# A change to a kernel

A Trainium2 kernel in raw Bass. Each change is traced through the code before it is run; then its result is given, and at the end why.

## The inputs

From the reference program:

~~~python
D_MODEL = 1024
BATCH = 1
SEQ = 1024
DEPTH = 1
CHUNK = 64
HEAD_DIM = 64
D_MIX = D_MODEL
ROPE_THETA = 10000.0
NORM_EPS = 1e-6
SUBLN_EPS = 1e-5
NEG_INF = -1e30
SWA_WIDTH = D_MIX // 2
SWA_HEADS = SWA_WIDTH // HEAD_DIM
SWA_KV_HEADS = 2
SWA_GROUP = SWA_HEADS // SWA_KV_HEADS
SWA_WINDOW = 128
SWA_WINDOW_CHUNKS = SWA_WINDOW // CHUNK
DIFF_WIDTH = D_MIX - SWA_WIDTH
DIFF_HEADS = DIFF_WIDTH // (2 * HEAD_DIM)
Q_BLOCK = 128
Q_A = SWA_HEADS * HEAD_DIM
K_A = SWA_KV_HEADS * HEAD_DIM
V_A = SWA_KV_HEADS * HEAD_DIM
G_A = SWA_WIDTH
Q_B = DIFF_HEADS * 2 * HEAD_DIM
K_B = DIFF_HEADS * 2 * HEAD_DIM
V_B = DIFF_HEADS * 2 * HEAD_DIM
G_B = DIFF_WIDTH
IN_COLS = [Q_A, K_A, V_A, G_A, Q_B, K_B, V_B, G_B]
SPLITS = [int(v) for v in np.cumsum(IN_COLS)[:-1]]
D_IN = int(sum(IN_COLS))
kernel_name = "hymba_swa_sink_diffattn_gated_trunk"
_drawn_inputs = setup_inputs
def setup_inputs(seed: int = 0) -> dict:
    key = jax.random.key(seed)
    ks = jax.random.split(key, 12)
    f32 = jnp.float32
    x = jax.random.normal(ks[0], (BATCH, SEQ, D_MODEL), f32)
    norm_w = 1.0 + 0.02 * jax.random.normal(ks[1], (DEPTH, D_MODEL), f32)
    w_in = jax.random.normal(ks[2], (DEPTH, D_MODEL, D_IN), f32) * D_MODEL ** -0.5
    sinks = 0.5 * jax.random.normal(ks[3], (DEPTH, SWA_HEADS), f32)
    lambda_q1 = 0.1 * jax.random.normal(ks[4], (DEPTH, HEAD_DIM), f32)
    lambda_k1 = 0.1 * jax.random.normal(ks[5], (DEPTH, HEAD_DIM), f32)
    lambda_q2 = 0.1 * jax.random.normal(ks[6], (DEPTH, HEAD_DIM), f32)
    lambda_k2 = 0.1 * jax.random.normal(ks[7], (DEPTH, HEAD_DIM), f32)
    subln_w = 1.0 + 0.02 * jax.random.normal(ks[8], (DEPTH, 2 * HEAD_DIM), f32)
    w_o = jax.random.normal(ks[9], (DEPTH, D_MIX, D_MODEL), f32) * D_MIX ** -0.5
    final_norm_w = 1.0 + 0.02 * jax.random.normal(ks[10], (D_MODEL,), f32)
    return {"x": x, "norm_w": norm_w, "w_in": w_in, "sinks": sinks,
            "lambda_q1": lambda_q1, "lambda_k1": lambda_k1,
            "lambda_q2": lambda_q2, "lambda_k2": lambda_k2,
            "subln_w": subln_w, "w_o": w_o, "final_norm_w": final_norm_w}
def setup_inputs(seed=0):
    import zlib
    import numpy as np
    out = dict(_drawn_inputs(seed))
    spreads = {}
    factors = {'norm_w': 3.843,
     'sinks': 64.0,
     'lambda_k1': 5.688,
     'lambda_q2': 6.038,
     'subln_w': 25.096,
     'final_norm_w': 8.493}
    for name, (base, spread) in spreads.items():
        noise = np.random.default_rng([zlib.crc32(name.encode()), seed]).standard_normal(out[name].shape)
        drawn = base * np.exp(spread * noise) if base else spread * noise
        out[name] = __import__('jax').numpy.asarray(drawn.astype(out[name].dtype))
    for name, factor in factors.items():
        out[name] = (out[name] * factor).astype(out[name].dtype)
    return out
~~~

## The kernel

This version passes the check below. Parts that the changes do not touch are left out, as marked.

~~~python
from contextlib import ExitStack
import numpy as np
import concourse.bass as bass
from concourse import mybir
F32 = mybir.dt.float32
F32R = mybir.dt.float32r
ALU = mybir.AluOpType
ACT = mybir.ActivationFunctionType
AX_X = mybir.AxisListType.X
P = 128
S = 1024
D = 1024
HD = 64
KD = D // P
NS = S // P
HALF = 512
NEG = -1e30
CHUNK = 64
NB = 4
SCALE = HD ** -0.5
LAMBDA_INIT = 0.8 - 0.6
NORM_EPS = 1e-6
SUBLN_EPS = 1e-5
QA, KA, VA, GA, QB, KB, VB, GB = 0, 512, 640, 768, 1280, 1792, 2304, 2816
def weight_tiles():
    tiles = [("kb", 0), ("qb", 0), ("vb", 0)]
    for h, beside in zip(range(1, NB), (("va", 0), ("gb", 0), ("gb", 1))):
        tiles += [("kb", h), ("vb", h), ("qb", h), beside]
    tiles += [("qa", t) for t in range(4)] + [("ka", 0), ("gb", 2), ("gb", 3)] + [("ga", t) for t in range(4)]
    return tiles
TILES = weight_tiles()
NT = len(TILES)
STACKED = ("qb", "kb")
PROLOGUE = 4
WA = NB * NS
COLUMNS = {"qa": QA, "ka": KA, "va": VA, "ga": GA, "qb": QB, "kb": KB, "vb": VB, "gb": GB}
def make_plan():
    plan, waiting, unstacked, loads = [], [], [], []
    def project(half, a=0, b=3 * KD):
        plan.append(("proj", half, a, b))
    def evacuate(half):
        for n in loads:
            plan.append(("load", n + 2))
        loads.clear()
        plan.append(("copy", half))
        if half[1] == 1 and half[0] + 2 < NT:
            plan.append(("split", half[0] + 2))
            loads.append(half[0] + 2)
        waiting.append(half)
    def place(keep=0):
        while len(waiting) > keep:
            half = waiting.pop(0)
            plan.append(("place", half))
            if TILES[half[0]][0] in STACKED:
                unstacked.append(half)
    def stack():
        plan.extend(("stack", half) for half in unstacked)
        unstacked.clear()
    def settle(keep=0):
        place(keep)
        stack()
    def attend(w, ahead):
        for v in ahead[:-1]:
            plan.extend(("scores", v, m) for m in range(2) if v < WA or m == v % 2)
            plan.append(("softmax", v))
        for v in ahead[-1:]:
            plan.extend(("scores", v, m) for m in range(2) if v < WA or m == v % 2)
            plan.extend([("softmax", v)] if v < WA else [("values", w), ("softmax", v)])
        if w is not None and (not ahead or ahead[-1] < WA):
            plan.append(("values", w))
# ... lines 71 to 87 left out
        if half == (2, 0):
            attend(None, [0])
    settle()
    fills = []
    for h in range(1, NB):
        n = 3 + 4 * (h - 1)
        fills += [[x] for x in ((n, 0), (n, 1), (n + 1, 0), (n + 1, 1), (n + 2, 0), (n + 3, 0), (n + 2, 1), (n + 3, 1))]
    n = 3 + 4 * (NB - 1)
    fills += [[(n + t, 0), (n + t, 1)] for t in range(4)]
    fills += [[(t, h)] for t in range(n + 4, NT) for h in range(2)]
    steps = WA + 2 * NS
    fills += [[] for _ in range(steps - len(fills))]
    windowed_gates = 0
    for w in range(steps):
        fill = fills[w]
        if fill:
            project(fill[0])
            evacuate(fill[0])
        plan += [("turns", w)]
        stack()
        attend(w, [v for v in ([w + 1] if w < WA - 1 else [w + 1, w + 2] if w == WA - 1 else [w + 2]) if v < steps])
        place()
        if len(fill) == 2:
            project(fill[1])
            evacuate(fill[1])
            stack()
            place()
        if not fill and w >= WA:
            done = sum(st[0] == "split" for st in plan)
            for n in range(done, min(done + 2, NT + KD)):
                plan += [("split", n), ("load", n + 2)]
            ready = (w - WA + 1) // 2
            plan += [("gate", i) for i in range(windowed_gates, min(windowed_gates + 2, ready))]
            windowed_gates = min(windowed_gates + 2, ready)
    plan += [("gate", i) for i in range(windowed_gates, NS)]
    done = sum(st[0] == "split" for st in plan)
    for n in range(done, NT + KD):
        plan += [("split", n), ("load", n + 2)]
    plan += [("msplit", 0), ("msplit", 1)]
    for i in range(NS):
        plan += [("out", i), ("result", i)]
        plan += [("msplit", i + 2)] if i + 2 < NS else []
    return plan
PLAN = make_plan()
def build(nc, x, norm_w, w_in, sinks, lq1, lk1, lq2, lk2, subln_w, w_o, final_w, cos_t, sin_t, out):
    x_rows = x.rearrange("b (i p) d -> p (b i) d", p=P)
    out_rows = out.rearrange("b (i p) d -> p (b i) d", p=P)
    w_cols = w_in.rearrange("l (k p) c -> p (l k) c", p=P)
    with ExitStack() as ctx:
        def keep(name, shape, dt=F32):
            return ctx.enter_context(nc.sbuf_tensor(name, shape, dt))
        ident = keep("ident", [P, P])
        w_raw = keep("w_raw", [P, 2, KD, P])
# ... lines 141 to 162 left out
        with ExitStack() as early:
            def first(name, shape, dt=F32):
                return early.enter_context(nc.sbuf_tensor(name, shape, dt))
# ... lines 166 to 175 left out
            xT_hi = first("xT_hi", [P, KD, S], F32R)
            xT_lo = first("xT_lo", [P, KD, S], F32R)
        with ExitStack() as tail:
            def last_of(name, shape, dt=F32):
                return tail.enter_context(nc.sbuf_tensor(name, shape, dt))
            ka = last_of("ka", [P, 2, S])
            mixA = last_of("mixA", [P, 4, S])
            gA = last_of("gA", [P, 4, S])
            mix_hi = last_of("mix_hi", [P, 2, KD, P], F32R)
            mix_lo = last_of("mix_lo", [P, 2, KD, P], F32R)
            x_again = last_of("x_again", [P, 2, D])
            y = last_of("y", [P, 2, D])
            res = last_of("res", [P, 2, D])
            fin_w = last_of("fin_w", [P, D])
            unused = last_of("unused", [P, D])
            wo_hi = last_of("wo_hi", [P, KD, D], F32R)
            wo_lo = last_of("wo_lo", [P, KD, D], F32R)
        x_in = o_b[:].rearrange("p h i e -> p (h i e)").rearrange("p (b d) -> p b d", d=D)
        mixB = o_b[:].rearrange("p h i e -> p h (i e)")
        norm_row = at[:, 1, :]
        at_a = at[:].rearrange("p b (h k) -> p b h k", h=4)
        pr_a = pr[:].rearrange("p b (h k) -> p b h k", h=4)
        def psum(name, shape):
            return ctx.enter_context(nc.psum_tensor(name, shape, F32))
        pS = psum("pS", [P, 2, 1024])
        pT = psum("pT", [P, 2, HALF])
# ... lines 202 to 204 left out
        def sem(name):
            return ctx.enter_context(nc.semaphore(name))
# ... lines 207 to 215 left out
        x_norm = sem("x_norm")
        turn_ok = sem("turn_ok")
        turn_act = sem("turn_act")
        turn_dve = sem("turn_dve")
        xhi_ok = sem("xhi_ok")
        w_in_s = [sem(f"w_in{b}") for b in range(2)]
        w_hi_ok = sem("w_hi_ok")
        w_lo_ok = sem("w_lo_ok")
        proj_ok = sem("proj_ok")
        copy_ok = sem("copy_ok")
        gate_ok = sem("gate_ok")
        swap_s = [sem(f"swap{b}") for b in range(2)]
        rope_mul = sem("rope_mul")
# ... lines 229 to 233 left out
        scores_ok = [sem(f"scores_ok{m}") for m in range(2)]
        max_ok = [sem(f"max_ok{m}") for m in range(2)]
        exp_ok = [sem(f"exp_ok{m}") for m in range(2)]
        esink_ok = sem("esink_ok")
        at_ok = sem("at_ok")
        av_ok = sem("av_ok")
# ... lines 240 to 244 left out
        mhi_ok = sem("mhi_ok")
        mlo_ok = sem("mlo_ok")
        out_ok = sem("out_ok")
        y_ok = sem("y_ok")
# ... lines 249 to 253 left out
        stored = [sem(f"stored{b}") for b in range(2)]
        dve_chain = sem("dve_chain")
        pool_chain = sem("pool_chain")
        projs = [st[1] for st in PLAN if st[0] == "copy"]
        kind_of = [TILES[t][0] for t, _ in projs]
        number = {ph: n for n, ph in enumerate(projs)}
        n_attention = max(n for n, ph in enumerate(projs) if PLAN.index(("copy", ph)) < PLAN.index(("values", WA + 2 * NS - 1)))
        def count(n, kinds):
            return sum(k in kinds for k in kind_of[:n])
        ROTARY, VALUE, GATE = ("qa", "ka", "qb", "kb"), ("va", "vb"), ("ga", "gb")
        def bank_no(n):
            return n % 4 if n < PROLOGUE or n > n_attention else 4
        def bank(n):
            b = bank_no(n)
            return pP[:, :] if b == 4 else pS[:, b // 2, (b % 2) * HALF:(b % 2 + 1) * HALF]
        turns = []
        for st in PLAN:
            if st[0] == "xturn":
# ... lines 272 to 281 left out
        att_turns = [t for t in turns if t[0] == "a"]
        att_no = {t: n for n, t in enumerate(att_turns)}
        def turns_of(w):
            return [t for t in att_turns if t[1] == w]
        def turns_read(n, kinds):
            return sum(t[0] in kinds for t in turns[:n + 1])
        def wait_bank_free(pe, n):
            earlier = [j for j in range(n) if bank_no(j) == bank_no(n)]
            if earlier:
                pe.wait_ge(copy_ok, earlier[-1] + 1)
                if kind_of[earlier[-1]] in GATE:
                    pe.wait_ge(gate_ok, count(earlier[-1] + 1, GATE))
            if n > n_attention:
                pe.wait_ge(exp_ok[bank_no(n) // 2], WA + NS)
        def wait_stage_free(eng, n):
            if n < 2:
                return
            if kind_of[n - 2] == "gb":
                eng.wait_ge(turn_dve, turns_read(turn_no[("o", projs[n - 2])], ("x", "o")))
            elif kind_of[n - 2] == "ga":
                eng.wait_ge(gate_ok, count(n - 1, GATE))
            elif kind_of[n - 2] in VALUE:
                eng.wait_ge(turn_ok, turn_no[("v", projs[n - 2])] + 1)
            elif kind_of[n - 2] in STACKED:
                eng.wait_ge(stack_s[n % 2], stacked(n - 2))
            else:
                eng.wait_ge(rope_ok, count(n - 1, ROTARY))
        def swaps(n):
            return 64 * sum(kind_of[j] in ROTARY for j in range(n % 2, n + 1, 2))
        def stacked(n):
            return 16 * sum({"kb": 4, "qb": 8}.get(kind_of[j], 0) for j in range(n % 2, n + 1, 2))
        def tile_done(kind, j, half=1):
            return number[(TILES.index((kind, j)), half)] + 1
        def o_visit(w):
            return w // 4 if w < WA else NS + w - WA
        def visit(w):
            return w if w < WA else WA + (w - WA) // 2
        def o_stat(stat, v):
            return stat[:, 2 + v // 2, 4 * (v % 2):4 * (v % 2) + 4]
        def columns_a(i):
            return (P, P) if i == 0 else (CHUNK, P + CHUNK)
        block = ctx.enter_context(nc.Block())
        @block.sync
        def _(sp):
            def load_w(n):
                if n >= NT + KD:
                    return
                if n >= 2:
                    sp.wait_ge(w_hi_ok, n - 1)
                    sp.wait_ge(w_lo_ok, n - 1)
                b = n % 2
                if n >= NT:
                    e = n - NT
                    dst = w_raw[:, b].rearrange("p k c -> p (k c)")
                    for g in range(2):
                        r = g * 4 * HD + e * HD if e < 4 else e * P + g * HD
                        sp.dma_start(dst[g * HD:(g + 1) * HD], w_o[0, r:r + HD, :]).then_inc(w_in_s[b], 16)
                    return
                kind, j = TILES[n]
                for g in range(2):
                    if kind in ("qa", "ga"):
                        c = COLUMNS[kind] + g * 4 * HD + j * HD
                        sp.dma_start(w_raw[:, b, :, g * HD:(g + 1) * HD], w_cols[:, :, c:c + HD]).then_inc(w_in_s[b], 16)
                    else:
                        c = COLUMNS[kind] + j * P
                        k = slice(g * KD // 2, (g + 1) * KD // 2)
                        sp.dma_start(w_raw[:, b, k, :], w_cols[:, k, c:c + P]).then_inc(w_in_s[b], 16)
            sp.dma_start(x_in[:, 0, :], x_rows[:, 0, :]).then_inc(x_in_s[0], 16)
            sp.dma_start(norm_row, norm_w[0:1, :].broadcast_to([P, D])).then_inc(norm_in, 16)
            for b in range(1, 4):
                sp.dma_start(x_in[:, b, :], x_rows[:, b, :]).then_inc(x_in_s[b], 16)
            load_w(0)
            load_w(1)
            for dst, src in ((lam_in[:, 0], lq1[0:1, :].broadcast_to([P, HD])),
# ... lines 356 to 359 left out
                             (sink[:], sinks[0:1, :].broadcast_to([P, 8]))):
                sp.dma_start(dst, src).then_inc(const_in, 16)
            sp.dma_start(cos[:], cos_t).then_inc(table_in, 16)
            sp.dma_start(sin[:], sin_t).then_inc(table_in, 16)
# ... lines 364 to 416 left out
        def _(pe):
            def turn(t, blocks):
                n = turn_no[t]
                if n >= 2 and turns[n - 2][0] in ("x", "o"):
                    pe.wait_ge(turn_dve, turns_read(n - 2, ("x", "o")))
                elif n >= 2:
                    pe.wait_ge(turn_act, turns_read(n - 2, ("a", "v")))
                for k, src in enumerate(blocks):
                    tr = pe.transpose(pT[:, n % 2, k * P:(k + 1) * P], src, ident[:])
                tr.then_inc(turn_ok, 1)
            pe.wait_ge(const_ok, 1)
            for st in PLAN:
# ... lines 429 to 482 left out
                        pe.wait_ge(rope_ok, count(tile_done("ka", 0), ROTARY))
# ... lines 484 to 499 left out
                if st[0] == "values":
# ... lines 501 to 503 left out
                    for t in turns_of(w):
                        pe.wait_ge(turn_act, turns_read(turn_no[t], ("a", "v")))
                        src = aT[:, att_no[t] % 2, :]
                        if w < WA:
                            h, i = w // NS, w % NS
                            if i in (0, 4) and t[2] == 0:
                                v = ("v", (TILES.index(("vb", h)), i // 4))
                                pe.wait_ge(turn_act, turns_read(turn_no[v], ("a", "v")))
                            for k in range(4 * t[2], min(4 * t[2] + 4, i + 1)):
                                mm = pe.matmul(pO[:, (i % 4) * P:(i % 4 + 1) * P], src[:, (k % 4) * P:(k % 4 + 1) * P],
                                               vb[:, h % 2, k, :], start=(k == 0), stop=(k == i))
                        else:
                            i = (w - WA) // 2
                            if i == 0:
                                v = ("v", (TILES.index(("va", 0)), 1))
                                pe.wait_ge(turn_act, turns_read(turn_no[v], ("a", "v")))
                            k = i - len(turns_of(w)) + 1 + t[2]
                            mm = pe.matmul(pO[:, :], va[:, k, :], src, start=(t is turns_of(w)[0]),
                                           stop=(t is turns_of(w)[-1]))
                        mm.then_inc(av_ok, 1)
                if st[0] == "out":
                    i = st[1]
                    b = i % 2
                    if i == 0:
                        for m in range(2):
                            pe.wait_ge(exp_ok[m], WA + NS)
                        pe.wait_ge(w_hi_ok, NT + KD)
                        pe.wait_ge(w_lo_ok, NT + KD)
                    if i >= 2:
                        pe.wait_ge(y_ok, i - 1)
                    pe.wait_ge(mlo_ok, i + 1)
                    for c in range(2):
                        cols = slice(c * HALF, (c + 1) * HALF)
                        for q in range(3 * KD):
                            k, part = q // 3, q % 3
                            mm = pe.matmul(pS[:, b, cols], (mix_hi, mix_hi, mix_lo)[part][:, b, k, :],
                                           (wo_hi, wo_lo, wo_hi)[part][:, k, cols], start=(q == 0), stop=(q == 3 * KD - 1))
                    mm.then_inc(out_ok, 1)
        @block.scalar
        def _(act):
            def copy(out_, in_, scale=1.0):
                return nc.scalar.activation(out_, in_, ACT.Copy, scale=scale)
            for st in PLAN:
                if st[0] == "lambda":
                    act.wait_ge(lam_dot, 2)
                    nc.scalar.activation(lam_s[:, 2:4], lam_s[:, 0:2], ACT.Exp).then_inc(lam_exp, 1)
                if st[0] == "xsquare":
                    s = st[1]
                    act.wait_ge(x_in_s[s % 4], 16 * (s // 4 + 1))
                    if s:
                        act.wait_ge(x_ss, s)
                    nc.scalar.activation(pr[:, 0, :], x_in[:, s % 4, :], ACT.Square,
                                         accum_out=ss[:, 0, s:s + 1]).then_inc(x_ss, 1)
                if st[0] == "xturn":
                    s = st[1]
                    for r in range(2):
                        n = turn_no[("x", s, r)]
                        act.wait_ge(turn_ok, n + 1)
                        copy(xT_hi[:, 4 * r:4 * r + 4, s * P:(s + 1) * P],
                             pT[:, n % 2, :].rearrange("p (k s) -> p k s", k=4)).then_inc(xhi_ok, 1)
                if st[0] == "split":
                    n = st[1]
                    act.wait_ge(w_in_s[n % 2], 32 * (n // 2 + 1))
                    if n < NT:
                        if n >= 2:
                            act.wait_ge(proj_ok, number[(n - 2, 1)] + 1)
                        copy(w_hi[:, n % 2], w_raw[:, n % 2]).then_inc(w_hi_ok, 1)
                    else:
                        if n == NT:
                            act.wait_ge(proj_ok, len(projs))
                        copy(wo_hi[:, n - NT, :], w_raw[:, n % 2].rearrange("p k c -> p (k c)")).then_inc(w_hi_ok, 1)
                if st[0] == "copy":
                    n = number[st[1]]
                    act.wait_ge(proj_ok, n + 1)
                    wait_stage_free(act, n)
                    if kind_of[n] in GATE:
                        nc.scalar.activation(raw[:, n % 2, :], bank(n), ACT.Tanh, scale=0.5).then_inc(copy_ok, 1)
                    else:
                        copy(raw[:, n % 2, :], bank(n), SCALE if kind_of[n][0] == "q" else 1.0).then_inc(copy_ok, 1)
                if st[0] == "stack":
                    n = number[st[1]]
                    act.wait_ge(rope_ok, count(n + 1, ROTARY))
                    copy(swp[:, n % 2, :].bitcast(F32R), raw[:, n % 2, :]).then_inc(stack_hi, 1)
                if st[0] == "place" and TILES[st[1][0]][0] in VALUE:
                    n = turn_no[("v", st[1])]
                    (t, half), j = st[1], TILES[st[1][0]][1]
                    act.wait_ge(turn_ok, n + 1)
                    if TILES[t][0] == "vb":
                        if j >= 2:
                            act.wait_ge(av_ok, sum(x_[1] < NS * (j - 1) for x_ in att_turns))
                        dst = vb[:, j % 2, 4 * half:4 * half + 4, :]
                    else:
                        dst = va[:, 4 * half:4 * half + 4, :]
                    copy(dst, pT[:, n % 2, :].rearrange("p (k s) -> p k s", k=4)).then_inc(turn_act, 1)
                if st[0] == "softmax":
                    w = st[1]
# ... lines 600 to 617 left out
                if st[0] == "turns":
                    for t in turns_of(st[1]):
                        n, a = turn_no[t], att_no[t]
                        act.wait_ge(turn_ok, n + 1)
                        if a >= 2:
                            act.wait_ge(av_ok, a - 1)
                        width = P * min(4, st[1] % NS + 1 - 4 * t[2]) if st[1] < WA else HALF
                        copy(aT[:, a % 2, 0:width], pT[:, n % 2, 0:width]).then_inc(turn_act, 1)
                if st[0] == "values":
                    w = st[1]
                    if w >= WA or w % 4 == 3:
                        act.wait_ge(av_ok, att_no[turns_of(w)[-1]] + 1)
                    if w < WA and w % 4 == 3:
                        h, i = w // NS, w % NS
                        if w >= 7:
                            act.wait_ge(o_ss, w // 4)
                        nc.scalar.activation(o_sq[:], pO[:].rearrange("p (k e) -> p k e", k=4), ACT.Square)
                        copy(o_b[:, h, i - 3:i + 1, :], pO[:].rearrange("p (k e) -> p k e", k=4)).then_inc(o_copied, 1)
                    if w >= WA:
                        i, r = (w - WA) // 2, slice((w % 2) * HD, (w % 2 + 1) * HD)
                        copy(mixA[r, :, i * P:(i + 1) * P], pO[r, :].rearrange("p (k e) -> p k e", k=4)).then_inc(o_copied, 1)
                if st[0] == "msplit":
                    i = st[1]
                    if i == 0:
                        act.wait_ge(av_ok, len(att_turns))
                        act.wait_ge(turn_dve, turns_read(len(turns) - 1, ("x", "o")))
                    act.wait_ge(mixa_ok, i + 1)
                    if i >= 2:
                        act.wait_ge(out_ok, i - 1)
                    copy(mix_hi[:, i % 2, 0:4, :], mixA[:, :, i * P:(i + 1) * P])
                    copy(mix_hi[:, i % 2, 4:8, :], mixB[:, :, i * P:(i + 1) * P]).then_inc(mhi_ok, 1)
                if st[0] == "result":
                    i = st[1]
                    act.wait_ge(y_ok, i + 1)
                    if i >= 2:
                        act.wait_ge(stored[i % 2], 16 * (i // 2))
                    nc.scalar.activation(res[:, i % 2, :], y[:, i % 2, :], ACT.Square,
                                         accum_out=ss[:, 1, i:i + 1]).then_inc(y_ss, 1)
        @block.vector
        def _(dve):
            chain = [0]
            def link(ins):
                chain[0] += 1
                ins.then_inc(dve_chain, 1)
                dve.wait_ge(dve_chain, chain[0])
            for st in PLAN:
# ... lines 664 to 706 left out
                if st[0] == "place":
# ... lines 708 to 727 left out
                    if kind == "gb":
                        tn = turn_no[("o", st[1])]
                        dve.wait_ge(turn_ok, tn + 1)
                        dve.wait_ge(gate_ok, count(n + 1, GATE))
                        nc.vector.scalar_tensor_tensor(out=mixB[:, j, frames], in0=pT[:, tn % 2, :], scalar=sub_ws[:, 0:1],
                                                       in1=swp[:, n % 2, :], op0=ALU.mult,
                                                       op1=ALU.mult).then_inc(turn_dve, 1)
                if st[0] == "stack":
                    n = number[st[1]]
                    dve.wait_ge(stack_hi, count(n + 1, STACKED))
                    nc.vector.tensor_tensor(raw[:, n % 2, :].bitcast(F32R), raw[:, n % 2, :], swp[:, n % 2, :],
                                            ALU.subtract).then_inc(stack_lo, 1)
                if st[0] == "gate":
                    i = st[1]
                    dve.wait_ge(o_copied, NS + 2 * i + 2)
                    dve.wait_ge(gate_ok, count(len(projs), GATE))
                    rows = mixA[:, :, i * P:(i + 1) * P]
                    nc.vector.scalar_tensor_tensor(out=rows, in0=rows, scalar=0.5, in1=gA[:, :, i * P:(i + 1) * P],
                                                   op0=ALU.mult, op1=ALU.mult).then_inc(mixa_ok, 1)
                if st[0] == "softmax" and st[1] < WA:
                    w = st[1]
                    keys = (w % NS + 1) * P
                    for m in range(2):
                        dve.wait_ge(scores_ok[m], w + 1)
                        link(nc.vector.memset(pS[0:CHUNK, m, keys - CHUNK:keys], NEG))
                        nc.vector.tensor_reduce(nmax[:, m, 0:1], pS[:, m, 0:keys], AX_X, ALU.max,
                                                negate=True).then_inc(max_ok[m], 1)
                    for m in range(2):
                        dve.wait_ge(exp_ok[m], w + 1)
                    link(nc.vector.reciprocal(rinv[:, :, 0:1], rsum[:, :, 0:1]))
                    link(nc.vector.tensor_scalar(rinv[:, 1, 1:2], rinv[:, 1, 0:1], neg_lam[:, 0:1], None, ALU.mult))
# ... lines 759 to 761 left out
                    nc.vector.scalar_tensor_tensor(out=at[:, w % 2, 0:keys], in0=pr[:, 0, 0:keys], scalar=rinv[:, 0, 0:1],
                                                   in1=pr[:, 1, 0:keys], op0=ALU.mult, op1=ALU.add).then_inc(at_ok, 1)
                if st[0] == "softmax" and st[1] >= WA:
                    w = st[1]
# ... lines 766 to 773 left out
                    nc.vector.tensor_tensor(esink[:, 0, :], nmax[:, m, :], neg_sink[:, 4 * m:4 * m + 4],
                                            ALU.subtract).then_inc(max_ok[m], 1)
                    dve.wait_ge(exp_ok[m], visit(w) + 1)
                    dve.wait_ge(esink_ok, w - WA + 1)
                    link(nc.vector.tensor_tensor(rsum[:, m, :], rsum[:, m, :], esink[:, 1, :], ALU.add))
# ... lines 779 to 784 left out
                if st[0] == "values" and st[1] < WA and st[1] % 4 == 3:
                    v = o_visit(st[1])
                    dve.wait_ge(o_copied, v + 1)
                    nc.vector.tensor_reduce(o_stat(ss, v), o_sq[:], AX_X, ALU.add).then_inc(o_ss, 1)
                if st[0] == "values" and st[1] % 4 == 0 and 4 <= st[1] <= WA:
                    v = o_visit(st[1]) - 1 if st[1] < WA else NS - 1
                    dve.wait_ge(o_rstd, v + 1)
                    rows = o_b[:, v // 2, 4 * (v % 2):4 * (v % 2) + 4, :]
                    nc.vector.tensor_tensor(rows, rows, o_stat(rstd, v).unsqueeze(2).broadcast_to([P, 4, P]),
                                            ALU.mult).then_inc(o_norm, 1)
                if st[0] == "msplit":
                    i = st[1]
                    dve.wait_ge(mhi_ok, i + 1)
                    for g, mix in enumerate((mixA, mixB)):
                        lo = nc.vector.tensor_tensor(mix_lo[:, i % 2, 4 * g:4 * g + 4, :], mix[:, :, i * P:(i + 1) * P],
                                                     mix_hi[:, i % 2, 4 * g:4 * g + 4, :].bitcast(F32), ALU.subtract)
                    lo.then_inc(mlo_ok, 1)
                if st[0] == "result":
                    i = st[1]
                    b = i % 2
                    if i == 0:
                        dve.wait_ge(fin_in, 16)
                    dve.wait_ge(out_ok, i + 1)
                    dve.wait_ge(x_again_s[b], 16 * (i // 2 + 1))
                    nc.vector.tensor_tensor(y[:, b, :], pS[:, b, :], x_again[:, b, :], ALU.add).then_inc(y_ok, 1)
                    dve.wait_ge(y_rstd, i + 1)
                    nc.vector.scalar_tensor_tensor(out=res[:, b, :], in0=y[:, b, :], scalar=rstd[:, 1, i:i + 1],
                                                   in1=fin_w[:], op0=ALU.mult, op1=ALU.mult).then_inc(res_ok, 1)
        @block.gpsimd
        def _(pool):
            chain = [0]
            def link(ins):
                chain[0] += 1
                ins.then_inc(pool_chain, 1)
                pool.wait_ge(pool_chain, chain[0])
            def inverse_root(stat, sums, scale, eps, done):
                mean, root = stat
                link(nc.gpsimd.tensor_scalar(mean, sums, scale, eps, ALU.mult, ALU.add))
                nc.gpsimd.tensor_tensor(root, mean, minus_half[:, 0:root.shape[1]], ALU.pow).then_inc(done, 1)
            link(nc.gpsimd.memset(minus_half[:], -0.5))
            link(nc.gpsimd.memset(ident[:], 0.0))
            nc.gpsimd.affine_select(out=ident[:], in_=ident[:], compare_op=ALU.not_equal, fill=1.0, base=0,
                                    pattern=[[-1, P]], channel_multiplier=1).then_inc(const_ok, 1)
            for st in PLAN:
                if st[0] == "xnorm":
                    s = st[1]
                    pool.wait_ge(x_ss, s + 1)
                    inverse_root((ms[:, 0, s:s + 1], rstd[:, 0, s:s + 1]), ss[:, 0, s:s + 1], 1.0 / D, NORM_EPS, x_rstd)
                if st[0] == "split" and st[1] >= NT:
                    n = st[1]
                    pool.wait_ge(w_hi_ok, n + 1)
                    nc.gpsimd.tensor_tensor(wo_lo[:, n - NT, :], w_raw[:, n % 2].rearrange("p k c -> p (k c)"),
                                            wo_hi[:, n - NT, :].bitcast(F32), ALU.subtract).then_inc(w_lo_ok, 1)
                if st[0] == "copy" and TILES[st[1][0]][0] in ROTARY:
                    n = number[st[1]]
                    half = st[1][1]
                    frames = slice(half * HALF, (half + 1) * HALF)
                    if n == 0:
                        pool.wait_ge(table_in, 32)
                    pool.wait_ge(swap_s[n % 2], swaps(n))
                    nc.gpsimd.tensor_tensor(swp[:, n % 2, :], swp[:, n % 2, :], sin[:, frames],
                                            ALU.mult).then_inc(rope_mul, 1)
                if st == ("values", 3 * NS - 1):
                    for m in range(2):
                        pool.wait_ge(scores_ok[m], 3 * NS)
                    nc.gpsimd.memset(ka[:], 0.0).then_inc(ka_zero, 1)
                if st[0] == "values" and st[1] < WA and st[1] % 4 == 3:
                    v = o_visit(st[1])
                    pool.wait_ge(o_ss, v + 1)
                    inverse_root((o_stat(ms, v), o_stat(rstd, v)), o_stat(ss, v), 1.0 / P, SUBLN_EPS, o_rstd)
                if st[0] == "result":
                    i = st[1]
                    pool.wait_ge(y_ss, i + 1)
                    inverse_root((ms[:, 1, i:i + 1], rstd[:, 1, i:i + 1]), ss[:, 1, i:i + 1], 1.0 / D, NORM_EPS, y_rstd)
def rotary_tables():
    inv_freq = (1.0 / (np.float32(10000.0) ** (np.arange(0, HD, 2, dtype=np.float32) / np.float32(HD)))).astype(np.float32)
    freqs = np.arange(S, dtype=np.float32)[None, :] * inv_freq[:, None]
    c, s = np.cos(freqs.astype(np.float64)), np.sin(freqs.astype(np.float64))
    return (np.concatenate([c, c] * 2).astype(np.float32), np.concatenate([-s, s] * 2).astype(np.float32))
_INS = ["x", "norm_w", "w_in", "sinks", "lambda_q1", "lambda_k1", "lambda_q2", "lambda_k2", "subln_w", "w_o",
        "final_norm_w"]
def kernel(**inputs):
# ... lines 867 to 871 left out
    for name, a in [(n, inputs[n]) for n in _INS] + [("cos", cos_t), ("sin", sin_t)]:
        arrays[f"in_{name}"] = np.ascontiguousarray(a)
        args.append(nc.dram_tensor(f"in_{name}", arrays[f"in_{name}"].shape, F32, kind="ExternalInput").ap())
    args.append(nc.dram_tensor("out", (1, S, D), F32, kind="ExternalOutput").ap())
# ... lines 876 to 879 left out
~~~

## The check

Each version is built for the chip and then run in the instruction-level simulator with its race detector on. The run must end, and the outputs must be finite and agree with the reference within bounds. A version can fail by a data race, a semaphore race, a deadlock, NaN or inf, wrong values, a read of memory that it has not written, or a refusal by the build. The simulator fills memory that was never written with NaN and refuses most reads of bytes that still belong to an earlier tile.

## Change 1, to the kernel above

~~~diff
--- before.py
+++ after.py
@@ -24,9 +24,10 @@
 QA, KA, VA, GA, QB, KB, VB, GB = 0, 512, 640, 768, 1280, 1792, 2304, 2816
 def weight_tiles():
     tiles = [("kb", 0), ("qb", 0), ("vb", 0)]
-    for h, beside in zip(range(1, NB), (("va", 0), ("gb", 0), ("gb", 1))):
+    for h, beside in zip(range(1, NB), (("va", 0), ("qa", 0), ("qa", 1))):
         tiles += [("kb", h), ("vb", h), ("qb", h), beside]
-    tiles += [("qa", t) for t in range(4)] + [("ka", 0), ("gb", 2), ("gb", 3)] + [("ga", t) for t in range(4)]
+    tiles += [("qa", 2), ("qa", 3), ("ka", 0), ("gb", 0)] + [("ga", t) for t in range(4)]
+    tiles += [("gb", h) for h in range(1, NB)]
     return tiles
 TILES = weight_tiles()
 NT = len(TILES)
@@ -91,42 +92,34 @@
     fills = []
     for h in range(1, NB):
         n = 3 + 4 * (h - 1)
-        fills += [[x] for x in ((n, 0), (n, 1), (n + 1, 0), (n + 1, 1), (n + 2, 0), (n + 3, 0), (n + 2, 1), (n + 3, 1))]
-    n = 3 + 4 * (NB - 1)
-    fills += [[(n + t, 0), (n + t, 1)] for t in range(4)]
-    fills += [[(t, h)] for t in range(n + 4, NT) for h in range(2)]
+        fills += [(n, 0), (n, 1), (n + 1, 0), (n + 1, 1), (n + 2, 0), (n + 3, 0), (n + 2, 1), (n + 3, 1)]
+    fills += [(t, h) for t in range(3 + 4 * (NB - 1), NT) for h in range(2)]
     steps = WA + 2 * NS
-    fills += [[] for _ in range(steps - len(fills))]
     windowed_gates = 0
     for w in range(steps):
-        fill = fills[w]
-        if fill:
-            project(fill[0])
-            evacuate(fill[0])
+        if w < len(fills):
+            project(fills[w])
+            evacuate(fills[w])
         plan += [("turns", w)]
         stack()
         attend(w, [v for v in ([w + 1] if w < WA - 1 else [w + 1, w + 2] if w == WA - 1 else [w + 2]) if v < steps])
         place()
-        if len(fill) == 2:
-            project(fill[1])
-            evacuate(fill[1])
-            stack()
-            place()
-        if not fill and w >= WA:
-            done = sum(st[0] == "split" for st in plan)
-            for n in range(done, min(done + 2, NT + KD)):
-                plan += [("split", n), ("load", n + 2)]
-            ready = (w - WA + 1) // 2
-            plan += [("gate", i) for i in range(windowed_gates, min(windowed_gates + 2, ready))]
-            windowed_gates = min(windowed_gates + 2, ready)
+        if w == len(fills) - 1:
+            plan += [("load", n) for n in range(NT + 2, NT + KD)]
+            plan += [("split", NT), ("split", NT + 1)]
+        if w >= len(fills) - 6:
+            ready = min((w - WA + 1) // 2, windowed_gates + 2)
+            plan += [("gate", i) for i in range(windowed_gates, ready)]
+            windowed_gates = ready
+    plan += [("msplit", 0), ("msplit", 1)]
+    plan += [("split", NT + 2), ("split", NT + 3)]
     plan += [("gate", i) for i in range(windowed_gates, NS)]
-    done = sum(st[0] == "split" for st in plan)
-    for n in range(done, NT + KD):
-        plan += [("split", n), ("load", n + 2)]
-    plan += [("msplit", 0), ("msplit", 1)]
-    for i in range(NS):
-        plan += [("out", i), ("result", i)]
-        plan += [("msplit", i + 2)] if i + 2 < NS else []
+    plan += [("msplit", 2)]
+    plan += [("split", NT + e) for e in range(4, KD)]
+    plan += [("out", 0, 2), ("result", 0), ("msplit", 3), ("result", 1), ("msplit", 4)]
+    for i in range(2, NS):
+        plan += [("out", i, 1), ("result", i)]
+        plan += [("msplit", i + 3)] if i + 3 < NS else []
     return plan
 PLAN = make_plan()
 def build(nc, x, norm_w, w_in, sinks, lq1, lk1, lq2, lk2, subln_w, w_o, final_w, cos_t, sin_t, out):
@@ -179,17 +172,20 @@
             def last_of(name, shape, dt=F32):
                 return tail.enter_context(nc.sbuf_tensor(name, shape, dt))
             ka = last_of("ka", [P, 2, S])
+            _mix_place = last_of("mix_place", [P, 2, 2, KD, P])
+            gA = last_of("gA", [P, 4, S])
             mixA = last_of("mixA", [P, 4, S])
-            gA = last_of("gA", [P, 4, S])
-            mix_hi = last_of("mix_hi", [P, 2, KD, P], F32R)
-            mix_lo = last_of("mix_lo", [P, 2, KD, P], F32R)
             x_again = last_of("x_again", [P, 2, D])
             y = last_of("y", [P, 2, D])
             res = last_of("res", [P, 2, D])
             fin_w = last_of("fin_w", [P, D])
-            unused = last_of("unused", [P, D])
+            _sin_place = last_of("sin_place", [P, D])
             wo_hi = last_of("wo_hi", [P, KD, D], F32R)
+            with nc.sbuf_tensor("wo_in", [P, KD, D], F32) as wo_in:
+                pass
             wo_lo = last_of("wo_lo", [P, KD, D], F32R)
+        with ExitStack() as last:
+            mix_parts = last.enter_context(nc.sbuf_tensor("mix_parts", [P, 3, 2, KD, P], F32R))
         x_in = o_b[:].rearrange("p h i e -> p (h i e)").rearrange("p (b d) -> p b d", d=D)
         mixB = o_b[:].rearrange("p h i e -> p h (i e)")
         norm_row = at[:, 1, :]
@@ -257,12 +253,11 @@
         projs = [st[1] for st in PLAN if st[0] == "copy"]
         kind_of = [TILES[t][0] for t, _ in projs]
         number = {ph: n for n, ph in enumerate(projs)}
-        n_attention = max(n for n, ph in enumerate(projs) if PLAN.index(("copy", ph)) < PLAN.index(("values", WA + 2 * NS - 1)))
         def count(n, kinds):
             return sum(k in kinds for k in kind_of[:n])
         ROTARY, VALUE, GATE = ("qa", "ka", "qb", "kb"), ("va", "vb"), ("ga", "gb")
         def bank_no(n):
-            return n % 4 if n < PROLOGUE or n > n_attention else 4
+            return n % 4 if n < PROLOGUE else 4
         def bank(n):
             b = bank_no(n)
             return pP[:, :] if b == 4 else pS[:, b // 2, (b % 2) * HALF:(b % 2 + 1) * HALF]
@@ -291,8 +286,6 @@
                 pe.wait_ge(copy_ok, earlier[-1] + 1)
                 if kind_of[earlier[-1]] in GATE:
                     pe.wait_ge(gate_ok, count(earlier[-1] + 1, GATE))
-            if n > n_attention:
-                pe.wait_ge(exp_ok[bank_no(n) // 2], WA + NS)
         def wait_stage_free(eng, n):
             if n < 2:
                 return
@@ -318,21 +311,27 @@
             return w if w < WA else WA + (w - WA) // 2
         def o_stat(stat, v):
             return stat[:, 2 + v // 2, 4 * (v % 2):4 * (v % 2) + 4]
+        def wo_raw(e):
+            return w_raw[:, (NT + e) % 2].rearrange("p k c -> p (k c)") if e < 2 else wo_in[:, e, :]
+        def mix_part(i):
+            return (i + 1) % 3
+        def out_banks(i):
+            return pT[:].rearrange("p b c -> p (b c)") if i % 3 == 2 else pS[:, i % 3, :]
         def columns_a(i):
             return (P, P) if i == 0 else (CHUNK, P + CHUNK)
         block = ctx.enter_context(nc.Block())
         @block.sync
         def _(sp):
             def load_w(n):
-                if n >= NT + KD:
-                    return
-                if n >= 2:
+                if n == NT + 2:
+                    sp.wait_ge(proj_ok, len(projs))
+                if 2 <= n < NT + 2:
                     sp.wait_ge(w_hi_ok, n - 1)
                     sp.wait_ge(w_lo_ok, n - 1)
                 b = n % 2
                 if n >= NT:
                     e = n - NT
-                    dst = w_raw[:, b].rearrange("p k c -> p (k c)")
+                    dst = wo_raw(e)
                     for g in range(2):
                         r = g * 4 * HD + e * HD if e < 4 else e * P + g * HD
                         sp.dma_start(dst[g * HD:(g + 1) * HD], w_o[0, r:r + HD, :]).then_inc(w_in_s[b], 16)
@@ -522,23 +521,30 @@
                                            stop=(t is turns_of(w)[-1]))
                         mm.then_inc(av_ok, 1)
                 if st[0] == "out":
-                    i = st[1]
-                    b = i % 2
-                    if i == 0:
-                        for m in range(2):
-                            pe.wait_ge(exp_ok[m], WA + NS)
-                        pe.wait_ge(w_hi_ok, NT + KD)
-                        pe.wait_ge(w_lo_ok, NT + KD)
-                    if i >= 2:
-                        pe.wait_ge(y_ok, i - 1)
-                    pe.wait_ge(mlo_ok, i + 1)
-                    for c in range(2):
-                        cols = slice(c * HALF, (c + 1) * HALF)
-                        for q in range(3 * KD):
-                            k, part = q // 3, q % 3
-                            mm = pe.matmul(pS[:, b, cols], (mix_hi, mix_hi, mix_lo)[part][:, b, k, :],
-                                           (wo_hi, wo_lo, wo_hi)[part][:, k, cols], start=(q == 0), stop=(q == 3 * KD - 1))
-                    mm.then_inc(out_ok, 1)
+                    blocks = range(st[1], st[1] + st[2])
+                    for i in blocks:
+                        if i < 2:
+                            pe.wait_ge(exp_ok[i], WA + NS)
+                        elif i == 2:
+                            pe.wait_ge(turn_act, turns_read(len(turns) - 1, ("a", "v")))
+                            pe.wait_ge(turn_dve, turns_read(len(turns) - 1, ("x", "o")))
+                        else:
+                            pe.wait_ge(y_ok, i - 2)
+                        pe.wait_ge(mlo_ok, i + 1)
+                    for k in range(KD):
+                        if st[1] == 0:
+                            pe.wait_ge(w_hi_ok, NT + k + 1)
+                            pe.wait_ge(w_lo_ok, NT + k + 1)
+                        for i in blocks:
+                            mix_hi, mix_lo = mix_parts[:, mix_part(i), 0, k, :], mix_parts[:, mix_part(i), 1, k, :]
+                            for c in range(2):
+                                cols = slice(c * HALF, (c + 1) * HALF)
+                                for mix, wo in ((mix_hi, wo_hi), (mix_hi, wo_lo), (mix_lo, wo_hi)):
+                                    mm = pe.matmul(out_banks(i)[:, cols], mix, wo[:, k, cols],
+                                                   start=(k == 0 and mix is mix_hi and wo is wo_hi),
+                                                   stop=(k == KD - 1 and mix is mix_lo))
+                            if k == KD - 1:
+                                mm.then_inc(out_ok, 1)
         @block.scalar
         def _(act):
             def copy(out_, in_, scale=1.0):
@@ -571,7 +577,7 @@
                     else:
                         if n == NT:
                             act.wait_ge(proj_ok, len(projs))
-                        copy(wo_hi[:, n - NT, :], w_raw[:, n % 2].rearrange("p k c -> p (k c)")).then_inc(w_hi_ok, 1)
+                        copy(wo_hi[:, n - NT, :], wo_raw(n - NT)).then_inc(w_hi_ok, 1)
                 if st[0] == "copy":
                     n = number[st[1]]
                     act.wait_ge(proj_ok, n + 1)
@@ -638,14 +644,16 @@
                         copy(mixA[r, :, i * P:(i + 1) * P], pO[r, :].rearrange("p (k e) -> p k e", k=4)).then_inc(o_copied, 1)
                 if st[0] == "msplit":
                     i = st[1]
+                    if i == 2:
+                        for m in range(2):
+                            act.wait_ge(scores_ok[m], WA + NS)
                     if i == 0:
-                        act.wait_ge(av_ok, len(att_turns))
                         act.wait_ge(turn_dve, turns_read(len(turns) - 1, ("x", "o")))
                     act.wait_ge(mixa_ok, i + 1)
-                    if i >= 2:
-                        act.wait_ge(out_ok, i - 1)
-                    copy(mix_hi[:, i % 2, 0:4, :], mixA[:, :, i * P:(i + 1) * P])
-                    copy(mix_hi[:, i % 2, 4:8, :], mixB[:, :, i * P:(i + 1) * P]).then_inc(mhi_ok, 1)
+                    if i >= 3:
+                        act.wait_ge(out_ok, i - 2)
+                    copy(mix_parts[:, mix_part(i), 0, 0:4, :], mixA[:, :, i * P:(i + 1) * P])
+                    copy(mix_parts[:, mix_part(i), 0, 4:8, :], mixB[:, :, i * P:(i + 1) * P]).then_inc(mhi_ok, 1)
                 if st[0] == "result":
                     i = st[1]
                     act.wait_ge(y_ok, i + 1)
@@ -740,7 +748,7 @@
                 if st[0] == "gate":
                     i = st[1]
                     dve.wait_ge(o_copied, NS + 2 * i + 2)
-                    dve.wait_ge(gate_ok, count(len(projs), GATE))
+                    dve.wait_ge(gate_ok, count(tile_done("ga", 3), GATE))
                     rows = mixA[:, :, i * P:(i + 1) * P]
                     nc.vector.scalar_tensor_tensor(out=rows, in0=rows, scalar=0.5, in1=gA[:, :, i * P:(i + 1) * P],
                                                    op0=ALU.mult, op1=ALU.mult).then_inc(mixa_ok, 1)
@@ -796,8 +804,8 @@
                     i = st[1]
                     dve.wait_ge(mhi_ok, i + 1)
                     for g, mix in enumerate((mixA, mixB)):
-                        lo = nc.vector.tensor_tensor(mix_lo[:, i % 2, 4 * g:4 * g + 4, :], mix[:, :, i * P:(i + 1) * P],
-                                                     mix_hi[:, i % 2, 4 * g:4 * g + 4, :].bitcast(F32), ALU.subtract)
+                        hi, lo_ = (mix_parts[:, mix_part(i), part, 4 * g:4 * g + 4, :] for part in range(2))
+                        lo = nc.vector.tensor_tensor(lo_, mix[:, :, i * P:(i + 1) * P], hi.bitcast(F32), ALU.subtract)
                     lo.then_inc(mlo_ok, 1)
                 if st[0] == "result":
                     i = st[1]
@@ -806,7 +814,7 @@
                         dve.wait_ge(fin_in, 16)
                     dve.wait_ge(out_ok, i + 1)
                     dve.wait_ge(x_again_s[b], 16 * (i // 2 + 1))
-                    nc.vector.tensor_tensor(y[:, b, :], pS[:, b, :], x_again[:, b, :], ALU.add).then_inc(y_ok, 1)
+                    nc.vector.tensor_tensor(y[:, b, :], out_banks(i), x_again[:, b, :], ALU.add).then_inc(y_ok, 1)
                     dve.wait_ge(y_rstd, i + 1)
                     nc.vector.scalar_tensor_tensor(out=res[:, b, :], in0=y[:, b, :], scalar=rstd[:, 1, i:i + 1],
                                                    in1=fin_w[:], op0=ALU.mult, op1=ALU.mult).then_inc(res_ok, 1)
@@ -833,7 +841,7 @@
                 if st[0] == "split" and st[1] >= NT:
                     n = st[1]
                     pool.wait_ge(w_hi_ok, n + 1)
-                    nc.gpsimd.tensor_tensor(wo_lo[:, n - NT, :], w_raw[:, n % 2].rearrange("p k c -> p (k c)"),
+                    nc.gpsimd.tensor_tensor(wo_lo[:, n - NT, :], wo_raw(n - NT),
                                             wo_hi[:, n - NT, :].bitcast(F32), ALU.subtract).then_inc(w_lo_ok, 1)
                 if st[0] == "copy" and TILES[st[1][0]][0] in ROTARY:
                     n = number[st[1]]
~~~

### Trace

1. The diff, in order:
   - `weight_tiles`: the qa tiles go beside heads 2 and 3, gb0 moves after ka, and gb1 to gb3 go last.
   - `make_plan`: one fill per step. Loads NT+2..NT+7 come in one run at the last fill, and splits, gates, msplits and outs are reordered.
   - Tail SBUF: `mix_place`, swapped `gA`/`mixA`, `wo_in` under `wo_lo`, and `mix_parts` at the tail base.
   - `bank_no` and `wait_bank_free`: the `n_attention` cases go.
   - `load_w`: new waits, and a destination of `wo_raw(e)`.
   - PE "out": blocks 0 and 1 together, three PSUM homes, per-k waits.
   - ACT split and msplit; DVE gate, msplit and result; Pool split.

2. Tile counts. 3 + 12 + 4 + 4 + 3 gives NT = 26, as before. Fills are 24 + 22 = 46, for steps 0..45 of 48. ga0 to ga3 run at steps 32..39 and gb1 to gb3 at steps 40..45. Projection order inside a head keeps the old half pattern, so stage parity is unchanged. The place code for qa is left out, so an earlier qa destination cannot be checked here.

3. `n_attention`. The old plan had 24 + 4 + 14 = 42 fill steps, all before the last values step. No projection had n > n_attention, so the removed branches never fired. Nothing is lost.

4. SBUF places. `ka` is 8 KiB and `mix_place` 16 KiB. `mix_parts` is 3*2*8*128*4 = 24 KiB, exactly those two. `mix_part` gives blocks 0, 1, 2 the parts 1, 2, 0, so only block 2 lands on `ka`. Is `ka` still read then? ACT waits `scores_ok[m] >= WA + NS` at i == 2, after the last scores of each m, which closes it. `mixA` now occupies 40..56 KiB, where `mix_hi` and `mix_lo` stood. Those bytes are written from step 32 instead of at the end. The early tenants (lines 166 to 175) are left out, so this stays undecided.

5. `wo_in` against `wo_lo`. `wo_in` is opened and closed just before `wo_lo`, so `wo_in[:, e]` is `wo_lo[:, e]`. Pool computes `wo_lo = wo_raw - wo_hi` in place for e >= 2, element for element. ACT read the same bytes before, and Pool waits `w_hi_ok >= n + 1`. Closed. If the `xT` buffers lie under these bytes, SP waits `proj_ok >= len(projs)` at n == NT + 2, so PE has finished reading `xT`.

6. PSUM for "out".
   - Block 0 uses `pS[:, 0]` after `exp_ok[0] >= 40`; block 1 uses `pS[:, 1]` after `exp_ok[1] >= 40`.
   - Block 2 uses `pT` after all transposes are read through `turn_act` and `turn_dve`.
   - Block 3 returns to `pS[:, 0]` with `y_ok >= 1`, and block 7 to `pS[:, 1]` with `y_ok >= 5`, which is block 4's add. The period of three agrees.
   - Within a bank, start is set only at k == 0 on hi*hi, and each c has its own 512-column bank. Interleaving blocks 0 and 1 therefore clears no other group's bits, as the PSUM page of the Trainium skill states the rule.

7. Deadlock in the tail. msplit 3 needs `out_ok >= 1`, which comes from out(0,2). That needs `mlo_ok` 1 and 2 plus all wo splits, all earlier in the plan. out(2,1) needs `mlo_ok >= 3`, and msplit 2 comes earlier. Out i then waits for result i-3 and msplit i. Gates: at w = 40 two, at 41 four, then 5, 6, 6, 7, 7 and 8 at w = 47. Gate 7 needs `o_copied >= 24`, given by values 47 just before. msplit 0 needs `mixa_ok >= 1`, which is met. No cycle shows in the printed lines.

8. The load semaphores. Each load does two DMAs with `.then_inc(w_in_s[b], 16)`, so +32. ACT's split waits `act.wait_ge(w_in_s[n % 2], 32 * (n // 2 + 1))`. The old code made load n wait for `w_hi_ok` and `w_lo_ok` at n-1, that is for split n-2. Load n-2 of the same parity had therefore been waited for before load n was issued, and one load per semaphore was in flight.

9. The new guard is `if 2 <= n < NT + 2`. Load 28 waits only for `proj_ok`; loads 29..33 wait for nothing. The plan emits them consecutively, so SP issues 12 DMAs back to back: loads 28, 30, 32 on `w_in_s[0]` and 29, 31, 33 on `w_in_s[1]`. Does anything hold load 30 until 28 has been seen? No: the distinct `wo_in` slots were taken to make the waits needless, and they were dropped. Load 26 may also be outstanding, since split 26 follows the loads in the plan and load 28's only wait is on projections.

10. The numbers. Loads 0, 2, ..., 26 are 14 on parity 0, total 448. Split 28 waits 32 * 15 = 480. Loads 28, 30 and 32 are each free to give 32 increments toward 544. The value 480 can come from part of load 28 plus early engines of load 30. Split 29 on parity 1 (480 of 544) has the same fault, as do splits 30 and 31 against loads 32 and 33. Only splits 32 and 33 wait for the full total.

11. Does the SP queue order the completions? The DMA page of the Trainium skill says completion is not FIFO per issuing engine. It also says that two DMAs in flight on one semaphore let a wait pass before the earlier one has landed. So a pass of split 28's wait does not prove that `wo_in[:, 2, :]` is complete. Its copy into `wo_hi` would then be unordered with the DMA write. The two DMAs of one load sharing the semaphore are harmless, since the wait takes their sum.

12. Other shared counters: `swap_s[b]` and `stack_s[b]` are indexed by parity, and a stage slot is refilled only after the earlier one is consumed (`wait_stage_free`). `x_in_s` has one semaphore per slot. The kernel elsewhere keeps one user in flight, and the new loads are the exception.

13. Weighing. The `w_in_s` fault stands on printed lines and on every schedule as an ambiguous wait: increments of loads 28, 30 and 32 can all meet the wait for 480. The unseen tenant under `mixA` is only a possibility. The forecast is a semaphore race on `w_in_s` at the splits of the output weights. The same hole seen as memory would be a data race on `wo_in`, a second choice.

Verdict before the run: it fails with a semaphore race (chance of passing: 17 in 100).

### Result

The version failed with a semaphore race.

~~~text
SemaphoreRace: Activation (I-4388) waits for semaphore $117 w_in0 >= 448, which can be met by SP (I-437) (incremented it to 432), SP (I-438) (incremented it to 448) and also by SP (I-448) (incremented it to 496), SP (I-449) (incremented it to 512): on hardware the wait may pass after either.
~~~

## Trying a fix

Steps 9 and 10 found it. The message shows the earlier victim: split 26's wait for `w_in0` at 448, owed by load 26 (432, 448), can count load 30 (496, 512). Each `wo_in` slot needs its own semaphore; restored waits would remove the early loads.

~~~diff
--- before.py
+++ after.py
@@ -215,5 +215,5 @@
         turn_dve = sem("turn_dve")
         xhi_ok = sem("xhi_ok")
-        w_in_s = [sem(f"w_in{b}") for b in range(2)]
+        w_in_s = [sem(f"w_in{b}") for b in range(KD)]
         w_hi_ok = sem("w_hi_ok")
         w_lo_ok = sem("w_lo_ok")
@@ -314,4 +314,6 @@
         def wo_raw(e):
             return w_raw[:, (NT + e) % 2].rearrange("p k c -> p (k c)") if e < 2 else wo_in[:, e, :]
+        def load_sem(n):
+            return n % 2 if n < NT + 2 else n - NT
         def mix_part(i):
             return (i + 1) % 3
@@ -335,5 +337,5 @@
                     for g in range(2):
                         r = g * 4 * HD + e * HD if e < 4 else e * P + g * HD
-                        sp.dma_start(dst[g * HD:(g + 1) * HD], w_o[0, r:r + HD, :]).then_inc(w_in_s[b], 16)
+                        sp.dma_start(dst[g * HD:(g + 1) * HD], w_o[0, r:r + HD, :]).then_inc(w_in_s[load_sem(n)], 16)
                     return
                 kind, j = TILES[n]
@@ -570,5 +572,5 @@
                 if st[0] == "split":
                     n = st[1]
-                    act.wait_ge(w_in_s[n % 2], 32 * (n // 2 + 1))
+                    act.wait_ge(w_in_s[load_sem(n)], 32 * (n // 2 + 1) if n < NT + 2 else 32)
                     if n < NT:
                         if n >= 2:
~~~

`w_in0` and `w_in1` now end at 448 with loads 26 and 27. Loads 28 to 33 use entries 2 to 7, each raised only to the 32 that its split awaits, so no later increment can meet a wait. Six more semaphores should fit among 256. The remaining risk is a memory fault in left-out parts, such as an early tenant under the moved `mixA` or the destination of the earlier qa tiles. A pass is more likely than not. Chance of passing: 79 in 100.

The patched version passed the check.

The run confirms that separate semaphores remove the race and that none of the feared memory faults shows in the simulator; the patched version was not run on a chip. It cures the fault and leaves the loads as early as change 1 made them, for six more semaphores. All four hunks ran together, so none is proven alone. The forecast's memory risks were guesses at left-out lines.

## Why change 1 failed

Rule, from the message and the DMA page of the Trainium skill: a wait must not be satisfiable by increments of DMAs in flight other than the ones it stands for.

In the passing original, load n waited for `w_hi_ok >= n - 1`, hence for split n-2, so one load per semaphore was outstanding. A chip would be exposed to the failing version too: ACT could copy a partly stale `wo_raw`.

The trace in hindsight. Steps 8 to 11 decided it. Step 10 worked the fault at split 28 and listed splits 29 to 31, but the message reports split 26's wait, and split 27 on the other parity has the same shape. Step 9 had noted that load 26 may be outstanding, without following it to that wait.

Step 4 is false in "only block 2 lands on `ka`": `mix_part(5)` = 6 % 3 = 0, so block 5 does as well, guarded by `out_ok >= 3`. Step 1 is loose on the tiles: only qa0 and qa1 go beside heads 2 and 3, while qa2 and qa3 stay after the heads.

Step 4's doubt over `mixA` and early tenants rested on left-out lines; the patched version leaves that layout alone and passes, so it is settled for the simulator. Step 12's word on `swap_s` and `stack_s` also rested partly on left-out lines. Its "keeps one user in flight" is loose: the `cos` and `sin` loads share `table_in` with no wait between them, and the printed wait for 32 is safe because it asks for the sum of both.

To carry over. When loads get separate destinations and their issue guard is dropped, check whether they still share a completion semaphore. Start with the first wait still open when the unguarded loads are issued, not only the waits for those loads.
